# A change to a kernel

A Trainium2 kernel in raw Bass. Each change is traced through the code before it is run; then its result is given, and at the end why.

## The inputs

From the reference program:

~~~python
D_MODEL = 2048
BATCH = 1
SEQ = 256
DEPTH = 1
DEC_BATCH = 8
DEC_SEQ = 4
PAST_LEN = 2048
PAGE_SIZE = 128
SSM_EXPAND = 2
D_INNER = SSM_EXPAND * D_MODEL
HEAD_DIM = 64
SSM_HEADS = D_INNER // HEAD_DIM
N_GROUPS = 8
HEADS_PER_GROUP = SSM_HEADS // N_GROUPS
D_STATE = 128
CONV_WIDTH = 4
CONV_DIM = D_INNER + 2 * N_GROUPS * D_STATE
CHUNK = 128
S5_WIDTH = D_MODEL
S5_GROUP = 16
S5_GROUPS = S5_WIDTH // S5_GROUP
S5_STATE = 64
D_FF = ((8 * D_MODEL // 3 + 255) // 256) * 256
EPS = 1e-6
OFF_XBC = D_INNER
OFF_DT = OFF_XBC + CONV_DIM
OFF_U = OFF_DT + SSM_HEADS
OFF_GA = OFF_U + S5_WIDTH
OFF_GB = OFF_GA + D_MODEL
IN_DIM = OFF_GB + D_MODEL
kernel_name = 'hybrid_ssd_s5_gated_decoder_step'
~~~

The reference program's inputs, by name, type and shape:

~~~text
x_prompt: float32 [1, 256, 2048]
x_sample: float32 [8, 4, 2048]
state_ssm: float32 [1, 8, 64, 64, 128]
state_conv: float32 [1, 8, 3, 6144]
state_s5_re: float32 [1, 8, 128, 64]
state_s5_im: float32 [1, 8, 128, 64]
norm_mix_pre: float32 [1, 2048]
norm_mix_post: float32 [1, 2048]
norm_ffn_pre: float32 [1, 2048]
norm_ffn_post: float32 [1, 2048]
w_in: float32 [1, 2048, 16448]
conv_w: float32 [1, 4, 6144]
conv_b: float32 [1, 6144]
dt_bias: float32 [1, 64]
a_log: float32 [1, 64]
d_ssm: float32 [1, 64]
norm_ssm: float32 [1, 4096]
w_ssm_out: float32 [1, 4096, 2048]
s5_lambda_re: float32 [1, 128, 64]
s5_lambda_im: float32 [1, 128, 64]
s5_log_dt: float32 [1, 128]
s5_b_re: float32 [1, 128, 64, 16]
s5_b_im: float32 [1, 128, 64, 16]
s5_c_re: float32 [1, 128, 16, 64]
s5_c_im: float32 [1, 128, 16, 64]
s5_d: float32 [1, 2048]
w_glu: float32 [1, 2048, 4096]
w_out: float32 [1, 2048, 2048]
w_ffn_up: float32 [1, 2048, 11264]
w_ffn_down: float32 [1, 5632, 2048]
~~~

## The kernel

This version passes the check below. Parts that the changes do not touch are left out, as marked.

~~~python
from contextlib import ExitStack
import numpy as np
import concourse.bass as bass
from concourse import mybir
F32 = mybir.dt.float32
F32R = mybir.dt.float32r
ALU = mybir.AluOpType
ACT = mybir.ActivationFunctionType
ds = bass.ds
P = 128
D_MODEL = 2048
SEQ = 256
DB = 8
DL = 4
T = SEQ + DB * DL
TOK = [(0, 128), (128, 128), (256, 32)]
# ... lines 17 to 19 left out
NG = 8
HG = HEADS // NG
NS = 128
# ... lines 23 to 27 left out
D_FF = 5632
EPS = 1e-6
OFF_XBC = D_INNER
OFF_B = OFF_XBC + D_INNER
# ... lines 32 to 35 left out
KT = D_MODEL // P
# ... lines 37 to 39 left out
FT = D_FF // P
XR = 3 + SEQ + DB * (3 + DL)
XO = XR - 3
PAIRS = S5G // 2
NK = T // DL
PB = 8
# ... lines 46 to 55 left out
C_TAIL = C_IT1 + 28 * 7
C_GATE = C_TAIL + 20
C_GLU = C_GATE + 64
C_OUT = C_GLU + 64
C_UP = C_OUT + 32
# ... lines 61 to 80 left out
SHARED = {
# ... lines 82 to 86 left out
    'tbd_zero': ('dec_raw', 1), 'bbar_ready': ('a_exp', 1), 'u2_landed': ('x_landed', 48),
    'skip_landed': ('params_landed', 192), 's5_states_turned': ('x_rms', 2), 's5_states_ready': ('x_rstd', 2),
# ... lines 89 to 105 stand in the diff
NAMES = ['x_prompt', 'x_sample', 'state_ssm', 'state_conv', 'state_s5_re', 'state_s5_im',
         'norm_mix_pre', 'norm_mix_post', 'norm_ffn_pre', 'norm_ffn_post', 'w_in', 'conv_w', 'conv_b',
# ... lines 108 to 110 left out
OUTS = [('y_prompt', (1, SEQ, D_MODEL)), ('y_sample', (DB, DL, D_MODEL)),
# ... lines 112 to 123 left out
def build(nc, a, o):
    w_in = a['w_in'][0]
    w_ssm_out = a['w_ssm_out'][0]
    w_glu = a['w_glu'][0]
# ... lines 128 to 135 stand in the diff
    u_dram = nc.dram_tensor("u_scratch", (D_MODEL, DL * NK), F32, kind="Internal").ap()
    y5_dram = nc.dram_tensor("y5_scratch", (D_MODEL, DL * NK), F32, kind="Internal").ap()
    base = 16512
    top = nc.sbuf_usable_end
    used = {}
    def sb(name, shape, dt, at):
        n = 4
        for s in shape[1:]:
            n *= s
        end = (at + n + 31) // 32 * 32
        assert end <= top, (name, end, top)
        used[name] = (at, end)
        return nc.alloc_sbuf_tensor_at(name, list(shape), dt, offset=at), end
    at = base
    ident, at = sb("ident", [P, P], F32, at)
    ones, at = sb("ones", [P, P], F32, at)
    tri, at = sb("tri", [P, P], F32, at)
    btri, at = sb("btri", [32, 32], F32, at)
    bones, at = sb("bones", [32, 32], F32, at)
    bmask, at = sb("bmask", [96, DB], F32, at)
    eps1, at = sb("eps1", [P, 4], F32, at)
    sel, at = sb("sel", [P, 32], F32, at)
# ... lines 158 to 164 stand in the diff
    gcv, at = sb("gcv", [P, 5, 6], F32, at)
    gnv, at = sb("gnv", [P, 2, 4], F32, at)
    rstd, at = sb("rstd", [P, T], F32, at)
    sst, at = sb("sst", [P, T], F32, at)
    raw, at = sb("raw", [P, RING, 1024], F32, at)
    ring_raw_at = used["raw"][0]
    w_hi, at = sb("w_hi", [P, RING, 1024], F32R, at)
    w_lo, at = sb("w_lo", [P, RING, 1024], F32R, at)
    h_at = at
    h_hi, at = sb("h_hi", [P, KT, T], F32R, at)
    h_lo, at = sb("h_lo", [P, KT, T], F32R, at)
    free_at = at
    N_PRE, N_POST, N_FPRE, N_FPOST, V_CB, V_CW, V_NS, V_D5 = 0, 16, 32, 48, 64, 112, 304, 336
    ya, at = sb("ya", [P, KT, T], F32, at)
    ya_end = at
    y_hi, at = sb("y_hi", [P, 4, T], F32R, at)
    y_lo, at = sb("y_lo", [P, 4, T], F32R, at)
    craw, at = sb("craw", [P, 2, XR + 1], F32, at)
    cacc, at = sb("cacc", [P, 2, XO], F32, at)
    hist, at = sb("hist", [P, 6, 24], F32, at)
    cnew, at = sb("cnew", [P, 6, 27], F32, at)
    xc, at = sb("xc", [P, 2, 6, T], F32, at)
    zs, at = sb("zs", [P, 2, 4, T], F32, at)
    ssd_at = at
    xdt, at = sb("xdt", [P, 3, 512], F32, at)
    xw, at = sb("xw", [P, 4, 512], F32, at)
    btok, at = sb("btok", [P, 3, NS], F32, at)
    bm, at = sb("bm", [96, DB, NS], F32R, at)
    xws, _ = sb("xws", [96, 512], F32R, used["xw"][0] + 2 * 2048)
    bst, _ = sb("bst", [96, NS], F32R, used["btok"][0] + 2 * 4 * NS)
    cbm, at = sb("cbm", [P, T], F32, at)
    abc, at = sb("abc", [P, HG, T], F32, at)
    ee, at = sb("ee", [P, 4, 160], F32, at)
    ht, at = sb("ht", [P, 512], F32, at)
    offe, at = sb("offe", [P, 512], F32, at)
    yb, at = sb("yb", [P, 4, T], F32, at)
    h0, at = sb("h0", [P, 4, 4, NS], F32, at)
    h0t, at = sb("h0t", [P, 2, 512], F32, at)
    cst, _ = sb("cst", [24, 768], F32, used["h0t"][0])
    cout, at = sb("cout", [27, 768], F32, at)
    pout, at = sb("pout", [P, 512], F32, at)
    cth = craw[:, :, 3:3 + XO]
    th = craw[:, :, 3:3 + T]
    at = ssd_at
    xnat, at = sb("xnat", [P, 3, D_MODEL], F32, at)
    xts, at = sb("xts", [P, 3, T], F32, at)
    hf, at = sb("hf", [P, 3, T], F32, at)
    vraw, at = sb("vraw", [P, 4, P], F32, at)
    rowv, at = sb("rowv", [P, 3, HEADS], F32, at)
    dw, at = sb("dw", [P, 7, 3 * HEADS], F32, at)
    sx, at = sb("sx", [P, 4], F32, at)
    dtT, at = sb("dtT", [HEADS, T], F32, at)
    acsT, at = sb("acsT", [HEADS, T], F32, at)
    eacT, at = sb("eacT", [HEADS, T - P], F32, at)
    x_sq, _ = sb("x_sq", [P, D_MODEL], F32, h_at)
    at = used["ya"][0]
    qbd, at = sb("qbd", [P, 2, PB, P], F32, at)
    qbd2, at = sb("qbd2", [P, 2, PB, P], F32, at)
    pw5, at = sb("pw5", [P, 2, PB, P], F32, at)
    tm5, at = sb("tm5", [P, 2, 512], F32, at)
    en5, at = sb("en5", [P, 9, 2, PAIRS], F32, at)
    assert at <= used["xc"][0]
    x_at = used["xc"][0]
    u2, _ = sb("u2", [P, PAIRS, NK], F32, x_at)
    bbt, _ = sb("bbt", [P, 3, PAIRS, S5C], F32, x_at)
    uo, _ = sb("uo", [P, 2, T], F32, used["u2"][1] - 2 * T * 4)
    assert used["uo"][0] >= used["zs"][0] and used["uo"][1] <= used["zs"][0] + 4 * T * 4
    gs5, at = sb("gs5", [P, PAIRS, S5C], F32, used["u2"][1])
    sh5, at = sb("sh5", [P, 3, P], F32, at)
    bb5, at = sb("bb5", [P, 2, PAIRS, S5C], F32, at)
    assert used["bb5"][0] >= used["xdt"][0] and at <= used["xws"][0]
    ct5, at = sb("ct5", [P, 2, PAIRS, S5C], F32, at)
    pq5, at = sb("pq5", [P, 2, DL, PAIRS], F32, at)
    gth, at = sb("gth", [P, 2, T], F32, at)
    st5, at = sb("st5", [P, 72, 2, PAIRS], F32, top // 32 * 32 - 72 * 2 * PAIRS * 4)
    assert used["st5"][0] >= used["gth"][1] and used["gth"][1] >= used["abc"][0]
    cn5, at = sb("cn5", [P, 2, 8, P], F32, used["gth"][1])
    assert at <= used["abc"][1]
    sn5, at = sb("sn5", [PAIRS, 2, DB, P], F32, used["st5"][1] - 2 * DB * P * 4)
    assert used["sn5"][0] >= used["h0t"][0]
    pr5, at = sb("pr5", [P, 14, PAIRS], F32, used["craw"][0])
    ln5, at = sb("ln5", [PAIRS, 3, P], F32, at)
    ldt, at = sb("ldt", [PAIRS, 2], F32, at)
    assert used["ln5"][0] >= used["cacc"][0] and at <= used["cnew"][0]
    scr5, _ = sb("scr5", [P, 2, 2 * PAIRS], F32, used["cm"][0])
    rt5, _ = sb("rt5", [P, 2, P], F32, used["cm"][0])
    po5, at = sb("po5", [P, 2, DL, PAIRS], F32, used["tokv"][0])
    a4x, at = sb("a4x", [P, 2, PAIRS], F32, at)
    lam, at = sb("lam", [P, 3, PAIRS], F32, at)
    assert at <= used["tokv"][1]
    dd5, _ = sb("dd5", [P, PAIRS, S5C], F32, used["bb5"][0])
    tbd, _ = sb("tbd", [P, 2, PB, P], F32, used["pw5"][0])
    fin5, at = sb("fin5", [P, 2, 9, PAIRS], F32, used["ct5"][0])
    tmf, at = sb("tmf", [P, 9, PAIRS], F32, at)
    assert at <= used["ct5"][1]
    fo5, at = sb("fo5", [PAIRS, 18, P], F32, used["tbd"][0])
    assert at <= used["en5"][0]
    yt5, _ = sb("yt5", [P, KT, T], F32, used["u2"][0])
    gsq, at = sb("gsq", [P, 2, T], F32, used["bb5"][0])
    gar, at = sb("gar", [P, 2, T], F32, at)
    assert at <= used["bb5"][1]
    v_hi, at = sb("v_hi", [P, KT, T], F32R, used["st5"][0])
    v_lo, at = sb("v_lo", [P, KT, T], F32R, at)
    mixb, at = sb("mixb", [P, 4, 3, T], F32, used["ya"][0])
# ... lines 269 to 286 stand in the diff
        s0, s1, s2, s3 = side
        sems = {}
        def sem(name):
            name, _ = SHARED.get(name, (name, 0))
            if name not in sems:
                sems[name] = ctx.enter_context(nc.semaphore(name))
            return sems[name]
# ... lines 294 to 300 stand in the diff
        freed = sem("acc_freed")
        def reach(name, v):
            return sem(name), v + SHARED.get(name, (name, 0))[1]
        def wait(eng, name, v):
            if not isinstance(v, int) or v > 0:
                eng.wait_ge(*reach(name, v))
# ... lines 307 to 321 left out
        def _(sp):
            for c, (t0, n) in enumerate(TOK[:2]):
                sp.dma_start(xnat[:, c, :], a['x_prompt'][0, t0:t0 + n, :]).then_inc(sem("x_landed"), 16)
            sp.dma_start(xnat[0:32, 2, :], a['x_sample'].rearrange("b t d -> (b t) d")).then_inc(sem("x_landed"), 16)
            def load(c, q, slot, src, n=1024, two=False):
                if not isinstance(c, int) or c >= RING:
                    sp.wait_ge(lo_ready, c - (RING - 1))
                dst = raw[:, slot, 0:n]
                if two:
                    dst = dst.rearrange("p (t s n) -> p t s n", t=n // 256, s=2)
                    halves = [(dst[:, :, k, :], src[:, :, k, :]) for k in range(2)]
                else:
                    dst = dst.rearrange("p (t n) -> p t n", n=src.shape[-1])
                    halves = [(dst[:, 0:2], src[:, 0:2]), (dst[:, 2:], src[:, 2:])]
                for to, of in halves:
                    sp.dma_start(to, of).then_inc(landed[slot], 16)
            def rows(w, kc):
                return w[kc * 512:(kc + 1) * 512, :].rearrange("(t p) n -> p t n", p=P)
            def rows2(w, kc):
                return w[kc * 512:(kc + 1) * 512, :].rearrange("(t p) (s n) -> p t s n", p=P, s=2)
# ... lines 342 to 357 left out
                sp.wait_ge(sem("conv_rows_ready"), n + 1)
# ... lines 359 to 538 left out
            with sp.Fori(1, 4) as i:
                for b in range(4):
                    glu_chunks(i * 4 + b)
                    if b == 0:
                        sp.wait_ge(*reach("merged", i * 4 - 4))
                        mix_load(i * 4 - 1, 3)
                    else:
                        sp.wait_ge(*reach("merged", i * 4 + (b - 4)))
# ... lines 547 to 583 stand in the diff
            for m, v in ((ident, 0.0), (ones, 1.0), (tri, 1.0), (btri, 1.0), (bones, 1.0), (bmask, 1.0), (sh5, None)):
# ... lines 585 to 587 left out
            pool.affine_select(out=ident[:, :], in_=ident[:, :], compare_op=ALU.not_equal, fill=1.0,
# ... lines 589 to 636 left out
        def _(act):
            copy = lambda out, in_, **k: nc.scalar.activation(out, in_, ACT.Copy, **k)
# ... lines 639 to 646 left out
            for k, nm in enumerate(('dt_bias', 'a_log', 'd_ssm')):
                act.dma_start(rowv[:, k, :], a[nm].to_broadcast([P, HEADS])).then_inc(pl, 16)
            act.wait_ge(sem("x_landed"), 48)
            for c, (t0, n) in enumerate(TOK):
                wait(act, "x_squared", c)
                nc.scalar.activation(x_sq[0:n, :], xnat[0:n, c, :], ACT.Square, accum_out=sx[0:n, c:c + 1]).then_inc(sem("x_squared"), 1)
            act.wait_ge(sem("x_squared"), 3)
            act.wait_ge(sem("masks_made"), 26)
            nc.scalar.activation(sx[:, 0:2], sx[:, 0:2], ACT.Sqrt, scale=1.0 / D_MODEL, bias=eps1[:, 0:1]).then_inc(sem("x_rms"), 1)
            nc.scalar.activation(sx[0:32, 2:3], sx[0:32, 2:3], ACT.Sqrt, scale=1.0 / D_MODEL, bias=eps1[0:32, 0:1]).then_inc(sem("x_rms"), 1)
            act.wait_ge(sem("x_rstd_spread"), 1)
            copy(rstd[:, :], s3[:, 0:T]).then_inc(sem("rstd_copied"), 1)
# ... lines 659 to 669 stand in the diff
            act.wait_ge(sem("h_scaled"), KT)
            copy(h_hi[:, KT - 1, :], hf[:, (KT - 1) % 3, :]).then_inc(sem("h_rounded"), 1)
            def split(c, q, slot, n=1024):
                act.wait_ge(landed[slot], q * 32 + 32)
                if not isinstance(c, int) or c >= RING:
                    act.wait_ge(multiplied, c - (RING - 1))
                copy(w_hi[:, slot, 0:n], raw[:, slot, 0:n]).then_inc(hi_ready, 1)
            def split_at(g, t):
                split(chunk_at(g, t) + LEAD, quarter(g, t + LEAD), (t + LEAD) % 4)
            def conv_in(k, n, c_last, par):
                act.wait_ge(multiplied, c_last + 1)
# ... lines 681 to 685 left out
                src = acc_of(par, 8 + k // 2)[k % 2]
# ... lines 687 to 691 left out
                act.wait_ge(sem("conv_vectors"), n + 1)
                nc.scalar.activation(cacc[:, b, :], craw[:, b, 0:XO], ACT.Identity, bias=gcv[:, 0, k:k + 1],
                                     scale=gcv[:, 1, k:k + 1]).then_inc(sem("conv_tap0"), 1)
# ... lines 695 to 715 left out
                        act.wait_ge(sem("b_turned"), g + 1)
# ... lines 717 to 719 left out
                        copy(bst[32:64, :], s0[0:32, 256:384]).then_inc(sem("btok_ready"), 1)
                    if t == 5:
                        act.wait_ge(sem("xw_ready"), g * 4 + 4)
# ... lines 723 to 725 left out
                        act.wait_ge(sem("ht_ready"), g + 1)
# ... lines 727 to 739 left out
                        act.wait_ge(sem("y_gated"), g + 1)
# ... lines 741 to 743 left out
                            copy(y_hi[:, i, :], yb[:, i, :], scale=gnv[:, 0, i:i + 1]).then_inc(sem("y_rounded"), 1)
# ... lines 745 to 749 left out
                        act.wait_ge(sem("history_turned"), n + 1)
# ... lines 751 to 766 left out
                        copy(cout[:, 512:768], s3[0:27, 0:256]).then_inc(sem("conv_rows_ready"), 1)
# ... lines 768 to 782 left out
            act.wait_ge(sem("acs_turned"), 1)
            copy(acsT[:, :], s1[0:HEADS, 0:T]).then_inc(sem("acs_copied"), 1)
            nc.scalar.activation(eacT[:, :], s1[0:HEADS, P:T], ACT.Exp).then_inc(sem("acs_copied"), 1)
            act.wait_ge(sem("acs_copied"), 2)
# ... lines 787 to 817 left out
            def norm(k, scale, eps, summed=None):
                act.wait_ge(*reach(*(summed or ("squares_summed", min(k, 3)))))
                act.activation(rstd[:, :], s0[:, 0:T], ACT.Sqrt, scale=scale, bias=eps1[:, eps:eps + 1]).then_inc(sem("rms_ready"), 1)
            def splits(k, c0, t):
                act_c = k * 4 + (c0 + t + LEAD)
                split(act_c, k + (c0 + t + LEAD) // 4, (t + LEAD) % 4)
# ... lines 824 to 830 left out
                    act.wait_ge(sem("heads_ready"), NG)
# ... lines 832 to 917 left out
                    copy(v_hi[:, feature_tile(i), :], yt5[:, i, :]).then_inc(sem("v_rounded"), 1)
# ... lines 919 to 968 left out
            def glu(k, b):
# ... lines 970 to 973 left out
                nc.scalar.activation(gl[:, b, 0, :], acc[2 * ((129 + b) % 2) + 1][:, 0:T], ACT.Tanh, scale=0.25).then_inc(sem("glu_tanh"), 1)
                act.wait_ge(*reach("glu_summed", k + 1))
                copy(mg_hi[:, ds(k, 1), :].rearrange("p o t -> p (o t)"), gl[:, b, 1, :]).then_inc(sem("glu_rounded"), 1)
# ... lines 977 to 979 left out
            with act.Fori(1, 8) as i:
                glu(i * 2, 0)
                glu(i * 2 + 1, 1)
            def squared(k, b, c_last, s_sq, s_sum, sq, base_og):
                for m in range(2):
# ... lines 985 to 1017 stand in the diff
                up(i * 2, 0)
                up(i * 2 + 1, 1)
            def down(k, b, last=False):
                for t in range(12):
                    tt = t + LEAD
                    if last and tt >= 12:
# ... lines 1024 to 1029 stand in the diff
            with act.Fori(1, 3) as i:
                down(i * 2, 0)
# ... lines 1032 to 1042 stand in the diff
            def split(c, slot, n=1024):
                dve.wait_ge(hi_ready, c + 1)
                tt(w_lo[:, slot, 0:n], raw[:, slot, 0:n], w_hi[:, slot, 0:n].bitcast(F32), ALU.subtract).then_inc(lo_ready, 1)
# ... lines 1046 to 1065 left out
                    dve.wait_ge(sem("xT_copied"), i + 1)
                    wait(dve, "h_ready", i - 2)
                    stt(hf[:, i % 3, :], xts[:, i % 3, :], vec[:, N_PRE + i:N_PRE + i + 1], rstd[:, :],
                        ALU.mult, ALU.mult).then_inc(sem("h_scaled"), 1)
# ... lines 1070 to 1285 left out
            dve.tensor_copy(tokv[:, ACS:ACS + 2, :], s2[:, 0:128].rearrange("p (c h) -> p c h", c=2))
            link(dve.tensor_copy(tokv[0:32, ACS + 2, :], s2[0:32, 128:192]))
            tt(tokv[:, DEC:DEC + 2, :], s3[:, 0:128].rearrange("p (c h) -> p c h", c=2), tokv[:, ACS:ACS + 2, :], ALU.subtract)
            tt(tokv[0:32, DEC + 2, :], s3[0:32, 128:192], tokv[0:32, ACS + 2, :], ALU.subtract)
            dve.tensor_copy(tokv[:, CDEC, :], s3[:, 64:128]).then_inc(sem("dec_raw"), 1)
            for t in range(8, 28):
# ... lines 1292 to 1299 stand in the diff
                side_work(t, 0, 0, True, True)
# ... lines 1301 to 1314 left out
            t0, t1, t2 = [bbt[:, k] for k in range(3)]
# ... lines 1316 to 1387 left out
            def norm(k):
                dve.wait_ge(sem("rms_ready"), k)
                dve.reciprocal(rstd[:, :], rstd[:, :]).then_inc(sem("rstd_ready"), 1)
                dve.wait_ge(sem("rstd_ready"), k)
            def splits(k, c0, t):
                split(k * 4 + (c0 + t + LEAD), (t + LEAD) % 4)
            def tile(v, i):
                return v[:, ds(i, 1), :].rearrange("p o t -> p (o t)")
# ... lines 1396 to 1545 left out
            def glu(k, b, q):
# ... lines 1547 to 1555 left out
                dve.wait_ge(freed, k + 1)
                gb = mixb[:, b, 2, :].rearrange("p (k j) -> p k j", j=DL)
                stt(gb, gb, 1.0, v.rearrange("p (j k) -> p k j", j=DL), ALU.add, ALU.mult).then_inc(sem("glu_gated"), 1)
                dve.wait_ge(*reach("glu_gated", k + 1))
                dve.wait_ge(*reach("mix_normed", k + 1))
                stt(v, mixb[:, b, 2, :], 0.25, skip, ALU.mult, ALU.add).then_inc(sem("glu_summed"), 1)
                dve.wait_ge(*reach("glu_summed", k + 1))
                dve.wait_ge(*reach("glu_rounded", k + 1))
                tt(tile(mg_lo, k), v, tile(mg_hi, k).bitcast(F32), ALU.subtract).then_inc(sem("merged"), 1)
            with dve.Fori(0, 4) as i:
# ... lines 1566 to 1625 stand in the diff
                for t in range(12):
                    tt_ = t + LEAD
# ... lines 1628 to 1634 stand in the diff
            down(1, 1)
            with dve.Fori(1, 3) as i:
                down(i * 2, 0)
# ... lines 1638 to 1651 stand in the diff
            one = dict(start=True, stop=True)
            def turn(out, in_):
                k = in_.shape[0]
                return pe.transpose(out, in_, ident[0:k, 0:k])
            def chunk(c, slot, pair, xh, xl, tiles, first, last, width=2 * P, split=None, between=None):
                pe.wait_ge(lo_ready, c + 1)
                n = len(tiles)
                for i, kt in enumerate(tiles):
                    if split is not None:
                        pe.wait_ge(sem("y_split"), split + i)
                    for m in range(width // P):
                        o_ = acc[2 * pair + m][:, 0:T]
                        at_ = i * width + m * P
                        wh, wl = w_hi[:, slot, at_:at_ + P], w_lo[:, slot, at_:at_ + P]
                        mm(o_, wh, xh[:, kt, :], start=first and i == 0, stop=False)
                        mm(o_, wh, xl[:, kt, :], start=False, stop=False)
                        done = mm(o_, wl, xh[:, kt, :], start=False, stop=last and i == n - 1)
                    if between:
                        between(i)
                done.then_inc(multiplied, 1)
# ... lines 1672 to 1869 left out
            def sum_squares():
                mm(s0[:, 0:T], ones[:, :], sst[:, :], **one).then_inc(sem("squares_summed"), 1)
# ... lines 1872 to 1910 left out
            def outgroup(k, c0, pair, xh, xl, ready=None):
                for kc in range(4):
                    if ready:
                        pe.wait_ge(*reach(ready, 4 * kc + 4))
                    chunk(k * 4 + (c0 + kc), kc, pair, xh, xl, range(4 * kc, 4 * kc + 4), kc == 0, kc == 3)
# ... lines 1916 to 2017 left out
            for z in range(SLOTS):
# ... lines 2019 to 2028 left out
                if z < GATE0:
                    k = 5 + (z - U_LATE) // 4
                    pair = (15 + k) % 2
# ... lines 2032 to 2035 left out
                else:
                    k = (z - GATE0) // 4
                    pair = (113 + k) % 2
# ... lines 2039 to 2043 left out
            pe.wait_ge(*reach("v_ready", 16))
            def glu(k, b, ready=None):
# ... lines 2046 to 2048 left out
                outgroup(k, C_GLU, (129 + b) % 2, v_hi, v_lo, ready)
            glu(0, 0)
            glu(1, 1)
# ... lines 2052 to 2076 stand in the diff
                up(i * 2 + 1, 1)
            def down(k, b, ready=None):
                pe.wait_ge(freed, k + (24 + FT - 1))
                for i in range(12):
                    tiles = range(4 * i, 4 * i + 4) if i < 8 else range(32 + 3 * (i - 8), 35 + 3 * (i - 8))
# ... lines 2082 to 2105 stand in the diff
    from concourse.bass_utils import run_bass_kernel_spmd as _run
    nc = _bacc.Bacc("TRN2", target_bir_lowering=False, num_devices=1)
# ... lines 2108 to 2117 left out
~~~

## The check

Each version is built for the chip and then run in the instruction-level simulator with its race detector on. The run must end, and the outputs must be finite and agree with the reference within bounds. A version can fail by a data race, a semaphore race, a deadlock, NaN or inf, wrong values, a read of memory that it has not written, or a refusal by the build. The simulator fills memory that was never written with NaN and refuses most reads of bytes that still belong to an earlier tile.

## Change 1, to the kernel above

~~~diff
--- before.py
+++ after.py
@@ -89,17 +89,22 @@
     's5_finals_turned': ('x_squared', 3), 'fo_copied': ('dt_act', 3), 'glu_tanh': ('z_tanh', 32),
     'glu_gated': ('z_done', 32), 'gate_tanh': ('conv_tanh', 48), 'mix_gated': ('conv_out', 48),
     'f_tanh': ('conv_tap0', 48), 'f_silu': ('seg_clamped', 24), 'f_out': ('seg_exp', 24),
-    'f_rounded': ('m_ready', 24), 'f_split': ('xdt_ready', 24), 'glu_summed': ('b_turned', 8),
+    'f_rounded': ('m_ready', 24), 'f_split': ('y_gated', 8), 'glu_summed': ('b_turned', 8),
     'glu_rounded': ('cb_ready', 8), 'merged': ('x01_turned', 8), 'm_squared': ('x2_turned', 8),
-    'm_normed': ('y0_ready', 8), 'x1_ready': ('y1_ready', 8), 'v_rounded': ('h_rounded', 16),
-    'v_ready': ('h_ready', 16), 'h2_scaled': ('h_scaled', 16), 'h2_rounded': ('h_rounded', 32),
-    'h2_ready': ('h_ready', 32), 'x1_landed': ('xT_landed', 16), 'gelu_arg': ('ht_ready', 8),
+    'x1_ready': ('y1_ready', 8), 'v_rounded': ('h_rounded', 16),
+    'v_ready': ('h_ready', 16), 'h2_rounded': ('h_rounded', 32),
+    'h2_ready': ('h_ready', 32), 'gelu_arg': ('ht_ready', 8),
     'gelu_tanh': ('ht_copied', 8), 'gelu_out': ('off1_ready', 8),
     'ya_stored': ('prompt_state_stored', 128), 'gate_stored': ('conv_stored', 768), 'mix_normed': ('off1_scaled', 8),
     'mix_landed0': ('h0_landed0', 256), 'mix_landed1': ('h0_landed1', 256), 'mix_landed2': ('h0_landed2', 256),
     'mix_landed3': ('h0_landed3', 256),
     'skip_masked': ('cm_ready', 8), 'skip_added': ('read_copied', 8), 'finals_done': ('off2_ready', 8),
     't_shifted': ('bst_ready', 8), 'c_landed': ('acs_landed', 512), 'b_landed': ('decay_landed', 256),
+    'mt_ready': ('x_turned', 16), 'm_turned': ('xT_copied', 16), 'mT_copied': ('xw_ready', 32),
+    'sums_ready': ('x_rstd_spread', 1), 'rms_tokens': ('acs_turned', 1), 'rstd_tokens': ('acs_copied', 2),
+    'x1_turned': ('history_turned', 8), 'x1_squares': ('conv_vectors', 8), 'rstd2_sum': ('group_vectors', 8),
+    'rstd2_spread': ('heads_ready', 8 + 16), 'rstd2_ready': ('xdt_ready', 24), 'f_scaled': ('conv_rows_ready', 8),
+    'fw_ready': ('y_rounded', 32), 'f_turned': ('cb_masked', 8), 'fT_copied': ('btok_ready', 8),
     'r_product': ('conv_tapped', 144), 'r_copied': ('conv_in_ready', 48), 't_product': ('conv_rows', 48),
     't_copied': ('heads_ready', 8), 'ya_front': ('history_ready', 8), 'o_products': ('xws_rounded', 8), 'o_matrices': ('xws_ready', 8),
 }
@@ -128,8 +133,7 @@
     w_out = a['w_out'][0]
     w_up = a['w_ffn_up'][0]
     w_down = a['w_ffn_down'][0]
-    xT_dram = nc.dram_tensor("xT_scratch", (P, KT * T), F32, kind="Internal").ap()
-    x1_dram = nc.dram_tensor("x1_scratch", (P, KT * T), F32, kind="Internal").ap()
+    x1_dram = nc.dram_tensor("x1_scratch", (T, D_MODEL), F32, kind="Internal").ap()
     acs_dram = nc.dram_tensor("acs_scratch", (HEADS, T), F32, kind="Internal").ap()
     eac_dram = nc.dram_tensor("eac_scratch", (HEADS, T - P), F32, kind="Internal").ap()
     mix_dram = nc.dram_tensor("mix_scratch", (P, 3, KT, T), F32, kind="Internal").ap()
@@ -158,7 +162,7 @@
     cm, at = sb("cm", [P, DB, 32], F32, at)
     vec, at = sb("vec", [P, 64 + 48 + 192 + 48], F32, at)
     dcol, at = sb("dcol", [P, HEADS // 2], F32, at)
-    sx2, at = sb("sx2", [P, 2], F32, at)
+    sx2, at = sb("sx2", [P, 8], F32, at)
     tokv, at = sb("tokv", [P, 13, HEADS], F32, at)
     DT, DTA, ACS, DEC, CDEC = 0, 3, 6, 9, 12
     gtv, at = sb("gtv", [P, 13, HG], F32, at)
@@ -269,18 +273,25 @@
     gl, at = sb("gl", [P, 2, 2, T], F32, at)
     mg_hi, at = sb("mg_hi", [P, KT, T], F32R, used["v_hi"][0] - 2 * KT * T * 4)
     mg_lo, at = sb("mg_lo", [P, KT, T], F32R, at)
-    mt, at = sb("mt", [P, KT, T], F32, ya_end)
+    mT, at = sb("mT", [P, 3, D_MODEL], F32, used["ya"][0])
+    mt, at = sb("mt", [P, 2, 2, T], F32, at)
     msq, at = sb("msq", [P, 3, T], F32, at)
     assert at <= used["mg_hi"][0]
-    x1, _ = sb("x1", [P, KT, T], F32, used["ya"][0])
+    x1T, at = sb("x1T", [P, 3, D_MODEL], F32, used["v_hi"][0])
+    ss2, at = sb("ss2", [P, 3, 4], F32, at)
+    fg, at = sb("fg", [P, 2, 3, T], F32, at)
     f_hi, at = sb("f_hi", [P, FT, T], F32R, free_at)
     f_lo, at = sb("f_lo", [P, FT, T], F32R, at)
-    fg, at = sb("fg", [P, 2, 2, T], F32, at)
-    fsq, at = sb("fsq", [P, 2, T], F32, at)
-    fT, at = sb("fT", [P, KT, T], F32, h_at)
-    x1r, at = sb("x1r", [P, KT, T], F32, at)
+    assert at <= used["ss2"][0]
+    fT, at = sb("fT", [P, 3, D_MODEL], F32, h_at)
+    xr0, at = sb("xr0", [P, D_MODEL], F32, at)
+    xr2b, at = sb("xr2b", [32, D_MODEL // 2], F32, at)
     assert at <= free_at
-    on, at = sb("on", [P, 3, D_MODEL], F32, free_at)
+    xr1, at = sb("xr1", [P, D_MODEL], F32, used["f_lo"][1])
+    xr2a, at = sb("xr2a", [32, D_MODEL // 2], F32, at)
+    fw, at = sb("fw", [P, 2, T], F32, at)
+    fsq, at = sb("fsq", [P, 2, T], F32, used["tokv"][0])
+    assert at <= used["tokv"][1]
     with ExitStack() as ctx:
         acc = [ctx.enter_context(nc.psum_tensor(f"acc{i}", [P, 512], F32)) for i in range(4)]
         side = [ctx.enter_context(nc.psum_tensor(f"side{i}", [P, 512], F32)) for i in range(4)]
@@ -294,7 +305,6 @@
         landed = [sem(f"chunk_landed{i}") for i in range(RING)]
         h0_landed = [sem(f"h0_landed{i}") for i in range(4)]
         h0_stored = [sem(f"h0_stored{i}") for i in range(4)]
-        xT_stored = [sem(f"xT_stored{i}") for i in range(3)]
         hi_ready = sem("w_hi_ready")
         lo_ready = sem("w_lo_ready")
         multiplied = sem("chunk_multiplied")
@@ -547,37 +557,51 @@
                         mix_load(i * 4 + (b - 1), b - 1)
             sp.wait_ge(*reach("merged", 12))
             mix_load(15, 3)
-            with sp.Fori(0, 8) as k:
+            def out_chunks(k):
                 for kc in range(4):
                     load(k * 4 + (C_OUT + kc), 0, kc, rows(w_out, kc)[:, :, ds(k * 256, 256)])
-            sp.wait_ge(*reach("merged", 16))
-            for k, s in enumerate(xT_stored):
-                sp.wait_ge(s, 16 * len(range(k, KT, 3)))
-            sp.dma_start(x1[:, :, :], xT_dram.rearrange("p (i t) -> p i t", i=KT)).then_inc(sem("xT_landed"), 16)
-            for c in range(4):
-                load(C_UP + c, 0, c, rows2(w_up, c)[:, :, :, 0:P], two=True)
-            sp.wait_ge(sem("x1_squared"), 16)
-            sp.dma_start(x1_dram.rearrange("p (i t) -> p i t", i=KT), x1[:, :, :]).then_inc(sem("x1_stored"), 16)
-            with sp.Fori(1, FT) as k:
+            for k in range(3):
+                out_chunks(k)
+            sp.wait_ge(multiplied, C_OUT)
+            for c, (t0, n) in enumerate(TOK[:2]):
+                sp.dma_start(x1T[:, c, :], a['x_prompt'][0, t0:t0 + n, :]).then_inc(sem("xT_landed"), 16)
+            sp.dma_start(x1T[0:32, 2, :], a['x_sample'].rearrange("b t d -> (b t) d")).then_inc(sem("xT_landed"), 16)
+            with sp.Fori(3, 8) as k:
+                out_chunks(k)
+            def up_chunks(k):
                 for kc in range(4):
                     load(k * 4 + (C_UP + kc), 0, kc, rows2(w_up, kc)[:, :, :, ds(k * P, P)], two=True)
+            up_chunks(0)
+            up_chunks(1)
+            sp.wait_ge(*reach("x1_ready", 12))
+            for c, (t0, n) in enumerate(TOK):
+                sp.dma_start(x1_dram[t0:t0 + n, :], x1T[0:n, c, :]).then_inc(sem("x1_stored"), 16)
+            with sp.Fori(2, FT) as k:
+                up_chunks(k)
             def down(k, i):
                 r0, n = (i * 4, 4) if i < 8 else (32 + (i - 8) * 3, 3)
                 src = w_down[r0 * P:(r0 + n) * P, :].rearrange("(t p) n -> p t n", p=P)[:, :, ds(k * 256, 256)]
                 load(k * 12 + (C_DOWN + i), 0, i % 4, src, n=n * 256)
             for i in range(12):
                 down(0, i)
-            sp.wait_ge(sem("x1_stored"), 16)
+            sp.wait_ge(sem("x1_stored"), 48)
             sp.wait_ge(multiplied, C_DOWN)
-            sp.dma_start(x1r[:, :, :], x1_dram.rearrange("p (i t) -> p i t", i=KT)).then_inc(sem("x1_landed"), 16)
+            sp.wait_ge(*reach("f_split", FT))
+            sp.dma_start(xr0[:, :], x1_dram[0:P, :]).then_inc(sem("x1_landed"), 16)
+            sp.dma_start(xr1[:, :], x1_dram[P:2 * P, :]).then_inc(sem("x1_landed"), 16)
+            sp.dma_start(xr2a[:, :], x1_dram[2 * P:T, 0:D_MODEL // 2]).then_inc(sem("x1_landed"), 16)
+            sp.dma_start(xr2b[:, :], x1_dram[2 * P:T, D_MODEL // 2:]).then_inc(sem("x1_landed"), 16)
             with sp.Fori(1, 8) as k:
                 for i in range(12):
                     down(k, i)
-            sp.wait_ge(sem("out_rows"), 12)
-            for c, (t0, n) in enumerate(TOK[:2]):
-                sp.dma_start(o['y_prompt'][0, t0:t0 + n, :], on[:, c, :]).then_inc(sem("y_stored"), 16)
-            sp.dma_start(o['y_sample'].rearrange("b t d -> (b t) d"), on[0:32, 2, :]).then_inc(sem("y_stored"), 16)
-            sp.wait_ge(sem("y_stored"), 48)
+            y_s = o['y_sample'].rearrange("b t d -> (b t) d")
+            for j in range(4):
+                cols = slice(j * 512, (j + 1) * 512)
+                for c, (t0, n) in enumerate(TOK):
+                    sp.wait_ge(sem("y_ready"), 3 * j + c + 1)
+                    dst = o['y_prompt'][0, t0:t0 + n, cols] if c < 2 else y_s[:, cols]
+                    sp.dma_start(dst, fT[0:n, c, cols]).then_inc(sem("y_stored"), 16)
+            sp.wait_ge(sem("y_stored"), 16 * 12)
         @block.gpsimd
         def _(pool):
             made = sem("masks_made")
@@ -659,11 +683,8 @@
             for i in range(KT):
                 act.wait_ge(sem("x_turned"), i + 1)
                 if i >= 3:
-                    act.wait_ge(xT_stored[i % 3], 16 * (i // 3))
                     act.wait_ge(sem("h_scaled"), i - 2)
                 copy(xts[:, i % 3, :], acc[i % 4][:, 0:T]).then_inc(sem("xT_copied"), 1)
-                act.wait_ge(sem("xT_copied"), i + 1)
-                act.dma_start(xT_dram[:, i * T:(i + 1) * T], xts[:, i % 3, :]).then_inc(xT_stored[i % 3], 16)
                 if i:
                     act.wait_ge(sem("h_scaled"), i)
                     copy(h_hi[:, i - 1, :], hf[:, (i - 1) % 3, :]).then_inc(sem("h_rounded"), 1)
@@ -985,33 +1006,53 @@
                     act.wait_ge(multiplied, c_last + 1)
                     wait(act, s_sum, k * 2 + (m - 1))
                     nc.scalar.activation(sq[:, m, :], acc[2 * ((base_og + b) % 2) + m][:, 0:T], ACT.Square).then_inc(sem(s_sq), 1)
+            def rows_copy(k, b, s_turned, s_copied, dst):
+                act.wait_ge(*reach(s_turned, k + 1))
+                cols = ds(k * 256, 256)
+                copy(dst[:, 0:2, cols], side[2 * b][:, :].rearrange("p (c n) -> p c n", c=2))
+                copy(dst[0:32, 2, cols], side[2 * b + 1][0:32, 0:256]).then_inc(sem(s_copied), 1)
+            def rms_tokens(n):
+                act.wait_ge(*reach("sums_ready", n))
+                act.activation(sx2[:, 2:4], s1[:, 256:258], ACT.Sqrt, scale=1.0 / D_MODEL, bias=eps1[:, 1:2])
+                act.activation(sx2[0:32, 4:5], s1[0:32, 258:259], ACT.Sqrt, scale=1.0 / D_MODEL,
+                               bias=eps1[0:32, 1:2]).then_inc(sem("rms_tokens"), 1)
             def proj(k, b):
                 for t in range(4):
                     splits(k, C_OUT, t)
+                    if t == 3 and not (isinstance(k, int) and k == 0):
+                        rows_copy(k - 1, 1 - b, "m_turned", "mT_copied", mT)
                 squared(k, b, k * 4 + (C_OUT + 3), "m_squared", "m_summed", msq, 145)
             proj(0, 0)
             proj(1, 1)
             with act.Fori(1, 4) as i:
                 proj(i * 2, 0)
                 proj(i * 2 + 1, 1)
-            norm(2, 1.0 / D_MODEL, 1)
-            for i in range(KT):
-                act.wait_ge(*reach("x1_ready", i + 1))
-                wait(act, "x1_summed", i - 1)
-                nc.scalar.activation(msq[:, i % 2, :], x1[:, i, :], ACT.Square).then_inc(sem("x1_squared"), 1)
-            norm(3, 1.0 / D_MODEL, 0, summed=("x1_summed", KT))
-            for i in range(KT):
-                act.wait_ge(*reach("h2_scaled", i + 1))
-                copy(h_hi[:, i, :], msq[:, i % 3, :]).then_inc(sem("h2_rounded"), 1)
+            rms_tokens(1)
+            rows_copy(7, 1, "m_turned", "mT_copied", mT)
+            splits(0, C_UP, 0)
+            for j in range(4):
+                for i in range(4 * j, 4 * j + 4):
+                    act.wait_ge(*reach("x1_turned", i + 1))
+                    copy(h_hi[:, i, :], side[i % 4][:, 0:T], scale=vec[:, N_FPRE + i:N_FPRE + i + 1]).then_inc(sem("h2_rounded"), 1)
+                for c, (t0, n) in enumerate(TOK):
+                    wait(act, "x1_squares", 3 * j + c)
+                    nc.scalar.activation(msq[0:n, 0:2, :].rearrange("p k t -> p (k t)")[:, 0:512], x1T[0:n, c, j * 512:(j + 1) * 512],
+                                         ACT.Square, accum_out=ss2[0:n, c, j:j + 1]).then_inc(sem("x1_squares"), 1)
+            act.wait_ge(*reach("rstd2_sum", 2))
+            act.activation(sx2[:, 5:8], ss2[:, :, 0:1].rearrange("p c o -> p (c o)"), ACT.Sqrt, scale=1.0 / D_MODEL,
+                           bias=eps1[:, 0:1]).then_inc(sem("rms_tokens"), 1)
             def up(k, b, last=False):
-                for t in range(4):
+                first = isinstance(k, int) and k == 0
+                for t in range(1 if first else 0, 4):
+                    if first and t == 3:
+                        act.wait_ge(*reach("rstd2_spread", 1))
+                        copy(rstd[:, :], s3[:, 0:T]).then_inc(sem("rstd2_ready"), 1)
                     splits(k, C_UP, t)
-                act.wait_ge(multiplied, k * 4 + (C_UP + 4))
+                act.wait_ge(*reach("f_scaled", k + 1))
                 wait(act, "f_split", k - 1)
-                nc.scalar.activation(fg[:, b, 0, :], acc[2 * ((153 + b) % 2)][:, 0:T], ACT.Tanh, scale=0.5).then_inc(sem("f_tanh"), 1)
+                nc.scalar.activation(fg[:, b, 0, :], fg[:, b, 1, :], ACT.Tanh, scale=0.5).then_inc(sem("f_tanh"), 1)
                 act.wait_ge(*reach("f_out", k + 1))
-                copy(f_hi[:, ds(k, 1), :].rearrange("p o t -> p (o t)"), fg[:, b, 1, :]).then_inc(sem("f_rounded"), 1)
-            act.wait_ge(sem("x1_stored"), 16)
+                copy(f_hi[:, ds(k, 1), :].rearrange("p o t -> p (o t)"), fg[:, b, 2, :]).then_inc(sem("f_rounded"), 1)
             up(0, 0)
             up(1, 1)
             with act.Fori(1, FT // 2) as i:
@@ -1024,6 +1065,8 @@
                         continue
                     n = 1024 if tt % 12 < 8 else 768
                     split(k * 12 + (C_DOWN + tt), k * 3 + (C_DOWN + tt) // 4, tt % 4, n)
+                    if t == 5 and not (isinstance(k, int) and k == 0):
+                        rows_copy(k - 1, 1 - b, "f_turned", "fT_copied", fT)
                 squared(k, b, k * 12 + (C_DOWN + 11), "f_squared", "f_summed", fsq, 197)
             down(0, 0)
             down(1, 1)
@@ -1032,11 +1075,8 @@
                 down(i * 2 + 1, 1)
             down(6, 0)
             down(7, 1, last=True)
-            norm(4, 1.0 / D_MODEL, 1)
-            for c, (t0, n) in enumerate(TOK):
-                for j in range(4):
-                    act.wait_ge(sem("out_turned"), 4 * c + j + 1)
-                    copy(on[0:n, c, j * 512:(j + 1) * 512], side[j][0:n, :]).then_inc(sem("out_rows"), 1)
+            rms_tokens(2)
+            rows_copy(7, 1, "f_turned", "fT_copied", fT)
         @block.vector
         def _(dve):
             tt, stt, ts = dve.tensor_tensor, dve.scalar_tensor_tensor, dve.tensor_scalar
@@ -1292,8 +1332,6 @@
                 split_at(-1, t)
                 side_work(t, -1, 1, False, True)
             dve.wait_ge(sem("dec_ready"), 1)
-            for k, s in enumerate(xT_stored):
-                dve.wait_ge(s, 16 * len(range(k, KT, 3)))
             for t in range(28):
                 if t >= 8:
                     split_at(0, t)
@@ -1566,60 +1604,86 @@
                 for b in range(4):
                     glu(i * 4 + b, b, i)
             dve.memset(sst[:, :], 0.0).then_inc(sem("sst_zero"), 1)
-            def summed(k, b, s_sq, s_sum, sq, dst, base_og):
+            def summed(k, b, s_sq, s_sum, sq, dst, s_dst, w, base_og):
                 for m in range(2):
                     dve.wait_ge(*reach(s_sq, k * 2 + (m + 1)))
-                    dve.tensor_copy(tile(dst, k * 2 + m), acc[2 * ((base_og + b) % 2) + m][:, 0:T]).then_inc(sem(s_sum + "_copied"), 1)
+                    ts(dst[:, m, :], acc[2 * ((base_og + b) % 2) + m][:, 0:T], vec[:, ds(k * 2 + (w + m), 1)], None,
+                       ALU.mult).then_inc(sem(s_dst), 1)
                     wait(dve, s_sum, k * 2 + m)
                     tt(sst[:, :], sst[:, :], sq[:, m, :], ALU.add).then_inc(sem(s_sum), 1)
-                dve.wait_ge(sem(s_sum + "_copied"), k * 2 + 2)
+                dve.wait_ge(*reach(s_dst, k * 2 + 2))
                 dve.wait_ge(*reach(s_sum, k * 2 + 2))
                 dve.tensor_copy(sx2[:, 0:1], eps1[:, 0:1]).then_inc(freed, 1)
+            def rstd_tokens(n):
+                dve.wait_ge(*reach("rms_tokens", n))
+                v, m = (sx2[:, 2:4], sx2[0:32, 4:5])
+                dve.reciprocal(v, v).then_inc(sem("rstd_tokens"), 1)
+                dve.reciprocal(m, m).then_inc(sem("rstd_tokens"), 1)
             def proj(k, b):
                 for t in range(4):
                     splits(k, C_OUT, t)
-                summed(k, b, "m_squared", "m_summed", msq, mt, 145)
-            dve.wait_ge(sem("sst_zero"), 1)
+                wait(dve, "m_turned", k - 1)
+                summed(k, b, "m_squared", "m_summed", msq, mt[:, b], "mt_ready", N_POST, 145)
+            dve.memset(ss2[:, :, :], 0.0).then_inc(sem("sst_zero"), 1)
+            dve.wait_ge(sem("sst_zero"), 2)
             proj(0, 0)
             proj(1, 1)
             with dve.Fori(1, 4) as i:
                 proj(i * 2, 0)
                 proj(i * 2 + 1, 1)
-            norm(2)
-            dve.memset(sst[:, :], 0.0).then_inc(sem("sst_zero"), 1)
-            dve.wait_ge(sem("xT_landed"), 16)
-            dve.wait_ge(sem("sst_zero"), 2)
-            for i in range(KT + 1):
-                if i < KT:
-                    stt(mt[:, i, :], mt[:, i, :], vec[:, N_POST + i:N_POST + i + 1], rstd[:, :], ALU.mult, ALU.mult).then_inc(sem("m_normed"), 1)
-                if 1 <= i <= KT:
-                    dve.wait_ge(*reach("m_normed", i))
-                    tt(x1[:, i - 1, :], x1[:, i - 1, :], mt[:, i - 1, :], ALU.add).then_inc(sem("x1_ready"), 1)
-            norm(3)
-            for i in range(KT + 1):
-                if i < KT:
-                    wait(dve, "h2_ready", i - 2)
-                    stt(msq[:, i % 3, :], x1[:, i, :], vec[:, N_FPRE + i:N_FPRE + i + 1], rstd[:, :],
-                        ALU.mult, ALU.mult).then_inc(sem("h2_scaled"), 1)
-                if i >= 1:
-                    dve.wait_ge(*reach("h2_scaled", i))
-                    dve.wait_ge(*reach("h2_rounded", i))
-                    tt(h_lo[:, i - 1, :], msq[:, (i - 1) % 3, :], h_hi[:, i - 1, :].bitcast(F32), ALU.subtract).then_inc(sem("h2_ready"), 1)
+            splits(0, C_UP, 0)
+            rstd_tokens(1)
+            dve.wait_ge(*reach("rstd_tokens", 2))
+            dve.wait_ge(sem("xT_landed"), 48)
+            def x1_block(j):
+                wait(dve, "mT_copied", 2 * j + 2)
+                for c, (t0, n) in enumerate(TOK):
+                    v = x1T[0:n, c, j * 512:(j + 1) * 512]
+                    stt(v, mT[0:n, c, j * 512:(j + 1) * 512], sx2[0:n, 2 + c:3 + c], v, ALU.mult, ALU.add).then_inc(sem("x1_ready"), 1)
+            def h2_remainder(j):
+                for i in range(4 * j, 4 * j + 4):
+                    dve.wait_ge(*reach("h2_rounded", i + 1))
+                    stt(h_lo[:, i, :], side[i % 4][:, 0:T], vec[:, N_FPRE + i:N_FPRE + i + 1], h_hi[:, i, :].bitcast(F32),
+                        ALU.mult, ALU.subtract).then_inc(sem("h2_ready"), 1)
+            x1_block(0)
+            x1_block(1)
+            h2_remainder(0)
+            x1_block(2)
+            h2_remainder(1)
+            x1_block(3)
+            h2_remainder(2)
+            h2_remainder(3)
+            dve.wait_ge(*reach("x1_squares", 12))
+            tt(ss2[:, :, 0:2], ss2[:, :, 0:2], ss2[:, :, 2:4], ALU.add).then_inc(sem("rstd2_sum"), 1)
+            dve.wait_ge(*reach("rstd2_sum", 1))
+            tt(ss2[:, :, 0:1], ss2[:, :, 0:1], ss2[:, :, 1:2], ALU.add).then_inc(sem("rstd2_sum"), 1)
+            dve.wait_ge(*reach("rms_tokens", 2))
+            dve.reciprocal(sx2[:, 5:8], sx2[:, 5:8]).then_inc(sem("rstd_tokens"), 1)
             def up(k, b):
-                for t in range(4):
+                for t in range(1 if isinstance(k, int) and k == 0 else 0, 4):
                     splits(k, C_UP, t)
                 pair = (153 + b) % 2
-                v = fg[:, b, 1, :]
+                a_, b_, v = fg[:, b, 1, :], fg[:, b, 2, :], fg[:, b, 2, :]
+                if isinstance(k, int) and k == 0:
+                    dve.wait_ge(*reach("rstd2_ready", 1))
+                dve.wait_ge(multiplied, k * 4 + (C_UP + 4))
+                wait(dve, "f_split", k - 1)
+                tt(a_, acc[2 * pair][:, 0:T], rstd[:, :], ALU.mult).then_inc(sem("f_scaled"), 1)
+                tt(b_, acc[2 * pair + 1][:, 0:T], rstd[:, :], ALU.mult).then_inc(freed, 1)
                 dve.wait_ge(*reach("f_tanh", k + 1))
-                stt(v, fg[:, b, 0, :], 1.0, acc[2 * pair][:, 0:T], ALU.add, ALU.mult).then_inc(sem("f_silu"), 1)
+                stt(a_, fg[:, b, 0, :], 1.0, a_, ALU.add, ALU.mult).then_inc(sem("f_silu"), 1)
                 dve.wait_ge(*reach("f_silu", k + 1))
-                tt(v, v, acc[2 * pair + 1][:, 0:T], ALU.mult).then_inc(sem("f_out"), 1)
+                tt(v, a_, b_, ALU.mult).then_inc(sem("f_out"), 1)
                 dve.wait_ge(*reach("f_out", k + 1))
-                dve.tensor_copy(sx2[:, 1:2], eps1[:, 0:1]).then_inc(freed, 1)
                 dve.wait_ge(*reach("f_rounded", k + 1))
                 tt(tile(f_lo, k), v, tile(f_hi, k).bitcast(F32), ALU.subtract).then_inc(sem("f_split"), 1)
-            dve.wait_ge(sem("x1_stored"), 16)
-            with dve.Fori(0, FT // 2) as i:
+            up(0, 0)
+            up(1, 1)
+            with dve.Fori(1, 10) as i:
+                up(i * 2, 0)
+                up(i * 2 + 1, 1)
+            dve.wait_ge(sem("x1_stored"), 48)
+            with dve.Fori(10, FT // 2) as i:
                 up(i * 2, 0)
                 up(i * 2 + 1, 1)
             def down(k, b, last=False):
@@ -1628,7 +1692,8 @@
                     if last and tt_ >= 12:
                         continue
                     split(k * 12 + (C_DOWN + tt_), tt_ % 4, 1024 if tt_ % 12 < 8 else 768)
-                summed(k, b, "f_squared", "f_summed", fsq, fT, 197)
+                wait(dve, "f_turned", k)
+                summed(k, b, "f_squared", "f_summed", fsq, fw, "fw_ready", N_FPOST, 197)
             dve.memset(sst[:, :], 0.0).then_inc(sem("sst_zero"), 1)
             dve.wait_ge(sem("sst_zero"), 3)
             down(0, 0)
@@ -1638,14 +1703,16 @@
                 down(i * 2 + 1, 1)
             down(6, 0)
             down(7, 1, last=True)
-            norm(4)
-            dve.wait_ge(*reach("x1_landed", 16))
-            for i in range(KT + 1):
-                if i < KT:
-                    stt(fT[:, i, :], fT[:, i, :], vec[:, N_FPOST + i:N_FPOST + i + 1], rstd[:, :], ALU.mult, ALU.mult).then_inc(sem("f_normed"), 1)
-                if i >= 1:
-                    dve.wait_ge(sem("f_normed"), i)
-                    tt(x1r[:, i - 1, :], x1r[:, i - 1, :], fT[:, i - 1, :], ALU.add).then_inc(sem("y_ready"), 1)
+            rstd_tokens(3)
+            dve.wait_ge(*reach("rstd_tokens", 5))
+            dve.wait_ge(sem("x1_landed"), 64)
+            for j in range(4):
+                dve.wait_ge(*reach("fT_copied", 2 * j + 2))
+                cols = slice(j * 512, (j + 1) * 512)
+                for c, (t0, n) in enumerate(TOK):
+                    x = (xr0[:, cols], xr1[:, cols], (xr2a, xr2b)[j // 2][:, (j % 2) * 512:(j % 2 + 1) * 512])[c]
+                    v = fT[0:n, c, cols]
+                    stt(v, v, sx2[0:n, 2 + c:3 + c], x, ALU.mult, ALU.add).then_inc(sem("y_ready"), 1)
         @block.tensor
         def _(pe):
             mm = pe.matmul
@@ -2052,25 +2119,62 @@
             with pe.Fori(1, 8) as i:
                 glu(i * 2, 0)
                 glu(i * 2 + 1, 1)
-            def proj(k, b, ready=None):
+            def rows_turn(src, b):
+                for m in range(2):
+                    for c, (t0, n) in enumerate(TOK):
+                        bank = side[2 * b][0:n, c * 256 + m * P:c * 256 + (m + 1) * P] if c < 2 else side[2 * b + 1][0:n, m * P:(m + 1) * P]
+                        last = turn(bank, src[:, m, t0:t0 + n])
+                return last
+            def m_turn(k, b):
+                pe.wait_ge(*reach("mt_ready", k * 2 + 2))
+                wait(pe, "mT_copied", k - 1)
+                rows_turn(mt[:, b], b).then_inc(sem("m_turned"), 1)
+            def f_turn(k, b):
+                pe.wait_ge(*reach("fw_ready", k * 2 + 2))
+                wait(pe, "fT_copied", k - 1)
+                rows_turn(fw, b).then_inc(sem("f_turned"), 1)
+            def token_sums():
+                for c, (t0, n) in enumerate(TOK):
+                    last = mm(s1[0:n, 256 + c:257 + c], sst[:, t0:t0 + n], ones[:, 0:1], **one)
+                last.then_inc(sem("sums_ready"), 1)
+            def proj(k, b):
                 pe.wait_ge(freed, k + 15)
-                outgroup(k, C_OUT, (145 + b) % 2, mg_hi, mg_lo, ready)
-            proj(0, 0, "merged")
+                for kc in range(4):
+                    if isinstance(k, int) and k == 0:
+                        pe.wait_ge(*reach("merged", 4 * kc + 4))
+                    chunk(k * 4 + (C_OUT + kc), kc, (145 + b) % 2, mg_hi, mg_lo, range(4 * kc, 4 * kc + 4), kc == 0, kc == 3)
+                    if kc == 1 and not (isinstance(k, int) and k == 0):
+                        m_turn(k - 1, 1 - b)
+            proj(0, 0)
             proj(1, 1)
             with pe.Fori(1, 4) as i:
                 proj(i * 2, 0)
                 proj(i * 2 + 1, 1)
+            pe.wait_ge(*reach("mT_copied", 7))
             pe.wait_ge(*reach("m_summed", 16))
-            sum_squares()
-            pe.wait_ge(sem("rms_ready"), 2)
+            token_sums()
+            m_turn(7, 1)
             for i in range(KT):
-                pe.wait_ge(sem("x1_squared"), i + 1)
-                last = mm(s0[:, 0:T], ones[:, :], msq[:, i % 2, :], start=i == 0, stop=i == KT - 1)
-                last.then_inc(sem("x1_summed"), 1)
-            def up(k, b, ready=None):
+                pe.wait_ge(*reach("x1_ready", 3 * (i // 4 + 1)))
+                if i == 0:
+                    pe.wait_ge(*reach("rms_tokens", 1))
+                if i == 2:
+                    pe.wait_ge(*reach("mT_copied", 8))
+                wait(pe, "h2_ready", i - 3)
+                for c, (t0, n) in enumerate(TOK):
+                    last = turn(side[i % 4][:, t0:t0 + n], x1T[0:n, c, i * P:(i + 1) * P])
+                last.then_inc(sem("x1_turned"), 1)
+            def up(k, b):
                 pe.wait_ge(freed, k + 23)
-                outgroup(k, C_UP, (153 + b) % 2, h_hi, h_lo, ready)
-            up(0, 0, "h2_ready")
+                outgroup(k, C_UP, (153 + b) % 2, h_hi, h_lo, "h2_ready" if isinstance(k, int) and k == 0 else None)
+            def rstd_spread():
+                pe.wait_ge(*reach("rstd_tokens", 3))
+                pe.wait_ge(*reach("h2_ready", 16))
+                for c, (t0, n) in enumerate(TOK):
+                    last = mm(s3[:, t0:t0 + n], sx2[0:n, 5 + c:6 + c].to_broadcast([n, P]), ident[0:n, 0:n], **one)
+                last.then_inc(sem("rstd2_spread"), 1)
+            up(0, 0)
+            rstd_spread()
             up(1, 1)
             with pe.Fori(1, FT // 2) as i:
                 up(i * 2, 0)
@@ -2082,24 +2186,17 @@
                     if ready:
                         pe.wait_ge(*reach(ready, tiles[-1] + 1))
                     chunk(k * 12 + (C_DOWN + i), i % 4, (197 + b) % 2, f_hi, f_lo, tiles, i == 0, i == 11)
+                    if i == 3 and not (isinstance(k, int) and k == 0):
+                        f_turn(k - 1, 1 - b)
             down(0, 0, "f_split")
             down(1, 1)
             with pe.Fori(1, 4) as i:
                 down(i * 2, 0)
                 down(i * 2 + 1, 1)
+            pe.wait_ge(*reach("fT_copied", 7))
             pe.wait_ge(*reach("f_summed", 16))
-            pe.wait_ge(sem("rms_ready"), 3)
-            sum_squares()
-            pe.wait_ge(sem("rstd_ready"), 4)
-            for c, (t0, n) in enumerate(TOK):
-                for j in range(4):
-                    if c:
-                        pe.wait_ge(sem("out_rows"), 4 * (c - 1) + j + 1)
-                    else:
-                        pe.wait_ge(sem("y_ready"), 4 * j + 4)
-                    for i in range(4):
-                        last = turn(side[j][0:n, i * P:(i + 1) * P], x1r[:, 4 * j + i, t0:t0 + n])
-                    last.then_inc(sem("out_turned"), 1)
+            token_sums()
+            f_turn(7, 1)
 def kernel(**inputs):
     import numpy as _np
     import concourse.bacc as _bacc
~~~

### Trace

1. The diff, in order.
 - `SHARED`: `f_split` moves to `y_gated`+8. New aliases cover the row turns, token sums, x1 turns and `rstd2_*`. `x1_landed` becomes its own semaphore.
 - DRAM: `xT_dram` goes; `x1_dram` becomes (T, D_MODEL).
 - SBUF: `sx2` has 8 columns. `mT`, `mt`, `x1T`, `ss2`, `fg`, `fT`, `xr0`, `xr1`, `xr2a`, `xr2b`, `fw` and `fsq` are laid out anew.
 - SP: x loads into `x1T`, x1 store, four reloads, twelve output stores.
 - ACT: the `xT_dram` store goes; `rows_copy`, `rms_tokens` and x1 squares are added; `up` starts from `fg`.
 - DVE: weighted evacuation, per-token x1, h2 remainder, rstd applied in `up`, row-wise final sum.
 - PE: `rows_turn`, `token_sums`, x1 turns and `rstd_spread`.

2. Space. From 16512 the constants reach 18496, `cm` 19520, `vec` 20928, `dcol` 21056, `sx2` 21088, `tokv` 24416, `gtv` 24832, `gcv` 24960, `gnv` 24992, `rstd` and `sst` 27296. The raw and split rings (RING=4) reach 76448 = `h_at`, and `free_at` is 113312. `fT` ends at 101024, `xr0` at 109216 and `xr2b` at 113312, exactly `free_at`. `f_hi` ends at 164000 and `f_lo` at 214688; then `xr1` 222880, `xr2a` 226976, `fw` 229280. The Trainium skill's SBUF page gives 224 KiB per partition, 229376, with the descriptor scratch seemingly below base 16512. That leaves 96 bytes. The value of `nc.sbuf_usable_end` is not printed, so a small risk stays.

3. With top 229376, `x1T` is 192512..217088, `ss2` ends at 217152 and `fg` at 224064. `mg_hi` starts at 155648. `mT` ends at 137888, `mt` at 142496 and `msq` at 145952, so the asserts hold. `fsq` takes 2304 of `tokv`'s 3328 bytes.

4. Does loading `x1T` overwrite `v_hi` or `v_lo` in use? SP has `sp.wait_ge(multiplied, C_OUT)`, so every GLU product is done. The `ss2` memset follows the last DVE glu, which depends on glu(15)'s accumulator. Closed.

5. Does `f_lo` overwrite `x1T` before it is stored? Tile k starts at 164000+1152k. Tile 19 ends at 187040; tile 24 is the first to reach 192512. DVE waits `x1_stored` 48 before k=20. SP stores after `x1_ready` 12, behind `up_chunks(0)` and `up_chunks(1)`, whose last load needs `lo_ready` C_UP+4. DVE supplies that at the latest in up(0), without needing the store. Neither hazard nor cycle.

6. Do `xr1` and `xr2a` land on live `ss2` or `fg`? They do overlap, but SP first waits `multiplied` C_DOWN and `f_split` FT. The last split itself waited `f_rounded`, so ACT's read is also over. `xr0` lies in the h region, whose readers are the up products. `fw` lies above `fg`.

7. Proj pipeline. DVE writes `mt[:, b]` for k after `m_turned` ≥ k-1, meaning turns 0..k-2. PE turns k-1 inside proj(k) at kc=1, after `mt_ready` 2k and `mT_copied` ≥ k-2 (argument k-1 less one). ACT copies row k-1 at t=3. For k=1 both reuse waits vanish and both banks are fresh. For k=4, DVE needs turns 0..2, the last issued in proj(3). At k=7, turn 6 happens inside and turn 7 after. ACT's t=3 split needs at most products already issued around the turn, so nothing circles.

8. Are whole banks defined before `rows_copy`? Two c by two m fill 4*128 = 512 columns of `side[2*b]`, and 256 columns of rows 0:32 in the next. `token_sums` writes s1 columns 256..258 after `mT_copied` 7, which released s1; turn 7 uses s2 and s3. The x1 turns wait `rms_tokens` 1 before i=0 and `mT_copied` 8 at i=2. Closed for bank conflicts too.

9. x1 loop. Turn i waits `x1_ready` 3(i//4+1) and `h2_ready` i-3. For i=4: `x1_ready` 6 comes from `x1_block(1)`, issued ahead of `h2_remainder(0)`, so DVE cannot hold it back. For i=8 the need is 9, from `x1_block(2)`, issued before `h2_remainder(1)`; turns 4..7 need only the first blocks. For i=15, `h2_ready` 12 comes from `h2_remainder(2)`. ACT and DVE read one bank in succession through `h2_rounded`.

10. `ss2` is zeroed for all partitions, so the sqrt over partitions 32..127 of column 2 sees zero plus eps. Twelve squares precede the sums. `rms_tokens` counts 1, 2, 3 and `rstd_tokens` 2, 3, 5, matching `rstd_tokens(3)` and the final wait of 5.

11. Order around `rstd_spread`: ACT stops at t=3 of up(0) for it, while PE must first finish up(0). Chunks through C_UP+2+LEAD are split by then, enough for C_UP+3 when LEAD is at least 1. `h2_ready` 16 releases s3. `rstd` is then copied and DVE waits `rstd2_ready`.

12. `up`: `f_scaled` follows the first accumulator read and `freed` both, and `freed` still counts one per k. Slot b reuse needs `f_split` k-1, covering k-2. Does the product read `b_` too early? The `f_silu` wait comes from a later instruction of the strict-FIFO Vector queue, after `b_` was written. The skill's stale-read warning concerns instructions with no semaphore wait between them, and one stands here.

13. Down: `fw` is single, and `wait(dve, "f_turned", k)` requires turn k-1, which PE issues in down(k) at i=3. DVE waits only after its splits, so PE gets there. `sst` is cleared after `rms_tokens` 1 proved the first sums read. The final stores wait `y_ready` 3j+c+1, in DVE's order.

14. Values: the norm weight goes on before the turn and rstd after it, while sums use raw accumulators. The rstd factor commutes through the up product. Eps columns 1, 0 and 1 match the old calls, and token rows match the input and output layout.

15. Alias bases: `x_turned` 16, `xT_copied` 16, `xw_ready` 32, `acs_copied` 2, `y_rounded` 32, `y_gated` 8 and `history_turned` 8 agree with printed counts. `group_vectors`, `cb_masked` and `heads_ready` 8+16 rest on omitted lines.

16. Removing `xT_stored` leaves `xts` guarded by `h_scaled` i-2, its only remaining reader. The other waits on it in the printed lines, SP's before the `x1` load and DVE's before the group 0 loop, go too, and no printed line still waits on it.

17. Forecast: no fault found. The riskiest access is `f_lo` over `x1T`, closed by `dve.wait_ge(sem("x1_stored"), 48)`. The residue is the 96-byte margin and unseen alias totals.

Verdict before the run: it passes the check (chance of passing: 79 in 100).

### Result

The version passed the check. It also gave the right result on a Trainium2 chip.

## Why change 1 passed

A near version failed with a data race:

~~~text
RaceCondition: Single-core race (core 0)
WRITE(sx2_60) without proper synchronization with prior op READ(sx2_60) which is DVE instruction #3155, but this WRITE is only synchronized with DVE instructions through #3145.
[cut]
~~~

From that version to this one:

~~~diff
--- before.py
+++ after.py
@@ -1704,5 +1704,5 @@
             down(6, 0)
             down(7, 1, last=True)
-            rstd_tokens(2)
+            rstd_tokens(3)
             dve.wait_ge(*reach("rstd_tokens", 5))
             dve.wait_ge(sem("x1_landed"), 64)
~~~

Columns 2:5 of `sx2` serve twice. ACT's final `rms_tokens(2)` writes square roots there, and DVE must invert them before the closing `stt`. `rms_tokens` rises three times: once in ACT's `rms_tokens(1)`, once after the sqrt into `sx2[:, 5:8]`, and once in ACT's `rms_tokens(2)`. The argument of ACT's function counts `sums_ready`, while DVE's `rstd_tokens(n)` counts `rms_tokens`, so the last ACT call is number 2 but its increment is number 3. `rstd_tokens(3)` therefore holds DVE until ACT has written.

In the near version, `rstd_tokens(2)` waited for a count already awaited before `dve.reciprocal(sx2[:, 5:8], sx2[:, 5:8])`. DVE could then read columns 2:5 after `down(7, 1, last=True)` without waiting for the new roots. ACT's write is ordered only after the DVE work that PE awaited through `f_summed` 16 ahead of `token_sums()`. The message shows such a gap: a write to `sx2_60` synchronized through DVE #3145, against a read at #3155. The message names neither the writing engine nor the columns. In the printed code the only writes of `sx2` outside DVE are ACT's square roots, so the late write is ACT's final sqrt; the DVE read is the reciprocal or the closing `stt`, which both run too early when the wait is short. The rule, that a read and a write of the same bytes need an ordering, comes from the message; the counts come from the code.

The trace in hindsight. The forecast was right. Step 10 decided it: it counts `rms_tokens` 1, 2, 3 and `rstd_tokens` 2, 3, 5 and ties them to `rstd_tokens(3)`. It did not follow the reuse of `sx2[:, 2:5]`, and step 17 named `f_lo` over `x1T` as the riskiest access instead. Steps 2, 11 and 15 rest partly on what is not printed: the value of the usable end of SBUF, LEAD, and several alias bases. The pass settles that the build accepted the space and that this build ran without deadlock or a reported race; the given chip result adds that the values were right there.

To carry over. When a small buffer is reused and one semaphore counts producers from several call sites, number every increment in order and check that each consumer's wait needs the increment of its own producer, not one already reached.
